# A change to a kernel

A Trainium2 kernel in raw Bass. Each change is traced through the code before it is run; then its result is given, and at the end why.

## The inputs

From the reference program:

~~~python
D_MODEL = 1024
BATCH = 1
SEQ = 512
DEPTH = 1
MIX_WIDTH = D_MODEL
ATTN_WIDTH = D_MODEL // 2
GDN_WIDTH = MIX_WIDTH - ATTN_WIDTH
DIFF_HEAD_DIM = 128
DIFF_QK_DIM = DIFF_HEAD_DIM // 2
DIFF_HEADS = ATTN_WIDTH // DIFF_HEAD_DIM
ATTN_BLOCK = 128
GDN_HEAD_DIM = 128
GDN_HEADS = GDN_WIDTH // GDN_HEAD_DIM
CONV_WIDTH = 4
GDN_CHUNK = 64
IN_COLS = 3 * ATTN_WIDTH + 4 * GDN_WIDTH + 2 * GDN_HEADS
N_KEYS = 128
N_EXPERTS = N_KEYS * N_KEYS
PEER_HEADS = 8
PEER_TOPK = 16
PEER_KEY_DIM = 256
PEER_HALF = PEER_KEY_DIM // 2
PEER_BLOCK = 128
MOD_CHUNKS = 6
NORM_EPS = 1e-6
NEG_INF = -1e30
kernel_name = "hymba_diffattn_gdn_peer_layer"
_drawn_inputs = setup_inputs
def setup_inputs(seed: int = 0) -> dict:
    key = jax.random.key(seed)
    ks = jax.random.split(key, 24)
    D = D_MODEL
    def nrm(k, shape, scale):
        return jax.random.normal(k, shape, jnp.float32) * scale
    dt = jnp.exp(jax.random.uniform(ks[10], (DEPTH, GDN_HEADS), jnp.float32,
                                    minval=math.log(1e-3), maxval=math.log(1e-1)))
    return {
        "x": nrm(ks[0], (BATCH, SEQ, D), 1.0),
        "c": nrm(ks[1], (BATCH, D), 1.0),
        "w_mod": nrm(ks[2], (DEPTH, D, MOD_CHUNKS * D), 0.5 * D ** -0.5),
        "b_mod": nrm(ks[3], (DEPTH, MOD_CHUNKS * D), 0.01),
        "pre_mix_gain": 1.0 + nrm(ks[4], (DEPTH, D), 0.02),
        "post_mix_gain": 1.0 + nrm(ks[5], (DEPTH, D), 0.02),
        "pre_ffn_gain": 1.0 + nrm(ks[6], (DEPTH, D), 0.02),
        "post_ffn_gain": 1.0 + nrm(ks[7], (DEPTH, D), 0.02),
        "w_in": nrm(ks[8], (DEPTH, D, IN_COLS), D ** -0.5),
        "conv_w": nrm(ks[9], (DEPTH, CONV_WIDTH, 3 * GDN_WIDTH), CONV_WIDTH ** -0.5),
        "a_log": jnp.log(jax.random.uniform(ks[11], (DEPTH, GDN_HEADS), jnp.float32,
                                             minval=1.0, maxval=16.0)),
        "dt_bias": dt + jnp.log(-jnp.expm1(-dt)),
        "lambda_q1": nrm(ks[12], (DEPTH, DIFF_QK_DIM), 0.1),
        "lambda_k1": nrm(ks[13], (DEPTH, DIFF_QK_DIM), 0.1),
        "lambda_q2": nrm(ks[14], (DEPTH, DIFF_QK_DIM), 0.1),
        "lambda_k2": nrm(ks[15], (DEPTH, DIFF_QK_DIM), 0.1),
        "attn_norm_gain": 1.0 + nrm(ks[16], (DEPTH, DIFF_HEAD_DIM), 0.02),
        "gdn_norm_gain": 1.0 + nrm(ks[17], (DEPTH, GDN_HEAD_DIM), 0.02),
        "w_out": nrm(ks[18], (DEPTH, MIX_WIDTH, D), MIX_WIDTH ** -0.5),
        "w_query": nrm(ks[19], (DEPTH, D, PEER_HEADS * PEER_KEY_DIM), D ** -0.5),
        "sub_keys": nrm(ks[20], (DEPTH, PEER_HEADS, 2, N_KEYS, PEER_HALF), PEER_HALF ** -0.5),
        "expert_down": nrm(ks[21], (DEPTH, N_EXPERTS, D), D ** -0.5),
        "expert_up": nrm(ks[22], (DEPTH, N_EXPERTS, D), D ** -0.5),
    }
def setup_inputs(seed=0):
    import zlib
    import numpy as np
    out = dict(_drawn_inputs(seed))
    spreads = {}
    factors = {'post_ffn_gain': 8.0, 'lambda_q2': 4.591, 'gdn_norm_gain': 3.018}
    for name, (base, spread) in spreads.items():
        noise = np.random.default_rng([zlib.crc32(name.encode()), seed]).standard_normal(out[name].shape)
        drawn = base * np.exp(spread * noise) if base else spread * noise
        out[name] = __import__('jax').numpy.asarray(drawn.astype(out[name].dtype))
    for name, factor in factors.items():
        out[name] = (out[name] * factor).astype(out[name].dtype)
    return out
~~~

## The kernel

This version passes the check below. Parts that the changes do not touch are left out, as marked.

~~~python
import math
from contextlib import ExitStack
import concourse.bass as bass
from concourse import mybir
F32 = mybir.dt.float32
F32R = mybir.dt.float32r
BF16 = mybir.dt.bfloat16
I32 = mybir.dt.int32
U32 = mybir.dt.uint32
ALU = mybir.AluOpType
ACT = mybir.ActivationFunctionType
AX_X = mybir.AxisListType.X
P = 128
D = 1024
SEQ = 512
KD = D // P
NB = SEQ // P
H = 4
HD = 128
QK = 64
CH = 64
NCH = SEQ // CH
EPS = 1e-6
NEG = -1e30
LOWEST = -3.4e38
LAMBDA_INIT = 0.8 - 0.6 * math.exp(0.0)
# ... lines 27 to 29 left out
T_VA, T_Z, T_KQ, T_GDN, T_OUT, T_QUERY = 0, 4, 8, 16, 28, 36
SLOT0 = T_KQ + 2
N_MOD = 48
# ... lines 33 to 42 left out
OH = 4
TOK4 = 4
def mod_order(m):
# ... lines 46 to 52 stand in the diff
    x1_dram = nc.dram_tensor("x1_scratch", (NB, P, D), F32).ap()
    with ExitStack() as ctx:
        def sem(name):
            return ctx.enter_context(nc.semaphore(name))
        cursor = [17408]
        def at(name, shape, dt, offset=None):
            size = 2 if dt == BF16 else 4
            for n in shape[1:]:
                size *= n
            offset = cursor[0] if offset is None else offset
            cursor[0] = offset + (size + 31) // 32 * 32
            assert cursor[0] <= 229344, (name, cursor[0])
            return nc.alloc_sbuf_tensor_at(name, shape, dt, offset=offset)
# ... lines 66 to 74 left out
        gate_m = at("gate_m", [P, D], F32)
        gate_f = at("gate_f", [P, D], F32)
# ... lines 77 to 80 left out
        act_hi = at("act_hi", [P, KD, SEQ], F32R)
        act_lo = at("act_lo", [P, KD, SEQ], F32R)
# ... lines 83 to 85 left out
        kdec = at("kdec", [P, NB, 512], F32)
        modx = at("modx", [P, 4, D], F32, phase)
        l2r = at("l2r", [P, 8, SEQ], F32, phase)
        modr = at("modr", [P, 4, D], F32)
        onat = at("onat", [P, NB, D], F32, cursor[0] - 4 * D * 4)
# ... lines 91 to 94 left out
        osq = at("osq", [P, NB * D], F32, kq)
        va = at("va", [P, NB, 512], F32)
        zs = at("zs", [P, NB, 512], F32)
        qkvT = at("qkvT", [P, 12, SEQ], F32)
# ... lines 99 to 101 left out
        TT = at("TT", [P, NB, 512], F32)
        PM = at("PM", [P, NB, 512], F32)
        after_t = cursor[0]
        bias = at("bias", [P, 2, 512], F32, t_base)
# ... lines 106 to 110 left out
        vbeta = at("vbeta", [P, NB, 512], F32, after_t)
        c_row = at("c_row", [P, D], F32, after_t + D * 4)
        masks = at("masks", [P, 10, P], F32)
        state = at("state", [P, 512], F32)
        vnew = at("vnew", [P, 512], F32)
        ones = at("ones", [P, P], F32, cursor[0] - 512 * 4)
        mrow = at("mrow", [P, 576], F32, cursor[0] + 3 * P * 4)
# ... lines 118 to 121 left out
        baT = at("baT", [8, SEQ], F32, kq + 2 * H * SEQ * 4 - SEQ * 4)
        baw_hi = at("baw_hi", [P, KD, 8], F32R, after_t + 2048)
        baw_lo = at("baw_lo", [P, KD, 8], F32R)
        xij = at("xij", [P, 2, P], I32, after_t)
        LT = at("LT", [P, NB, 512], F32, acts)
# ... lines 127 to 141 stand in the diff
        ssq = small[:, 4:8]
        rstd = small[:, 8:12]
        ssq2 = small[:, 32:40]
# ... lines 145 to 154 stand in the diff
        cursor[0] = phase
        S = at("S", [P, NB, 2 * PH, P], F32)
        stage = at("stage", [P, P, P], F32)
        keys = at("keys", [P, 2 * PH, P], F32, cursor[0] - P * P * 4)
        qTs = at("qTs", [P, 2, SEQ], F32)
        hfl2 = at("hfl2", [P, 2, SEQ], F32)
        cursor[0] = phase + (32 + 64) * 1024
# ... lines 162 to 164 left out
        cursor[0] = cand_at + OH * TOK4 * 2 * P * 4
# ... lines 166 to 182 left out
        cursor[0] = phase
# ... lines 184 to 199 left out
        s_modu = sem("mod_used")
# ... lines 201 to 213 left out
        s_silu = sem("silu_done")
# ... lines 215 to 223 left out
        s_sq = sem("qk_squares")
        s_l2 = sem("qk_norm_sums")
        s_l2r = sem("qk_norm_roots")
# ... lines 227 to 231 left out
        s_mx = sem("attn_max")
# ... lines 233 to 235 left out
        s_ptc = sem("attn_transposed_copied")
# ... lines 237 to 244 left out
        s_row = sem("gdn_decay_rows")
        s_du = sem("gdn_decay_args")
        s_de = sem("gdn_decay_exp")
        s_kg = sem("gdn_grams")
# ... lines 249 to 255 left out
        s_pp = sem("inv_P")
        s_pc = sem("inv_P_copied")
        s_tt = sem("inv_update")
# ... lines 259 to 270 stand in the diff
        s_omr = sem("head_roots")
        s_on = sem("heads_normed")
        s_oT = sem("o_transposed")
        s_ohi = sem("o_hi")
        s_olo = sem("o_lo")
# ... lines 276 to 310 left out
        def _(sp):
            dq = sp.dma_start
            dq(c_row[:], c.partition_broadcast(P)).then_inc(s_crow, 16)
            for b in range(NB):
                dq(xn[:, b, :], x[b]).then_inc(s_x, 16)
            for dst, src in [(gaincol[:], gain_cols), (modbcol[:], mod_bias_col), (baw[:], ba_w)]:
                dq(dst, src).then_inc(s_c, 16)
            def load_mod(m):
                if m >= 4:
                    sp.wait_ge(s_modu, m - 3)
                if m == 16:
                    sp.wait_ge(s_xT, KD)
                ring = modr if m < 16 else modx
                dq(ring[:, m % 4, :], mod_tiles[m]).then_inc(s_modl[m % 4], 16)
            def load_raw(n, src):
                if n >= RAW:
                    sp.wait_ge(s_lo, n - RAW + 1)
                dq(raw[:, n % RAW, :], src).then_inc(s_raw[n % RAW], 16)
            for m in range(16):
                load_mod(m)
# ... lines 331 to 337 stand in the diff
                dq(dst, src).then_inc(s_hc, 16)
            for n in range(4, T_OUT):
                load_raw(n, in_tiles[n])
                for m in range(2 * n + 8, min(2 * n + 10, N_MOD)):
# ... lines 342 to 348 stand in the diff
                load_raw(T_QUERY + n, query_tiles[n])
            sp.wait_ge(s_x1, NB)
            for b in range(NB):
                dq(x1_dram[b], xn[:, b, :]).then_inc(s_x1o, 16)
            sp.wait_ge(s_hlo, 2 * KD)
            sp.wait_ge(s_x1o, 16 * NB)
            dq(keys[:], keys_t).then_inc(s_key, 16)
# ... lines 356 to 359 left out
            def down_tiles(t0, count, gates_of=None):
                with sp.Fori(0, count // 4) as i:
                    for j in range(4):
                        t = i * 4 + (t0 + j)
                        sp.wait_ge(s_act, t + 1)
                        dq(act_dram[t], aout[:, j % 2, :]).then_inc(s_ast[j % 2], 16)
                        sp.wait_ge(s_lo, t + (T_DOWN + AHEAD - RAW + 1))
# ... lines 367 to 373 left out
            for b in range(NB):
# ... lines 375 to 378 left out
                sp.wait_ge(s_gev, RING + 32 * (b + 1))
                down_tiles(START[b] + BUILD + lead, STORE, b)
            done = START[b] + BUILD + STORE
            sp.wait_ge(s_gst, 16 * STORE * NB)
            for r in range(2):
                sp.wait_ge(s_ast[r], 16 * (done // 2))
# ... lines 385 to 405 left out
            for b in range(NB):
                sp.wait_ge(s_yo, b + 1)
                dq(out[b], yo[:, b, :]).then_inc(s_out, 16)
            sp.wait_ge(s_out, 16 * NB)
        @block.gpsimd
        def _(pool):
# ... lines 412 to 426 left out
            def lo(n, j):
                pool.wait_ge(s_hi, n + 1)
                g.tensor_tensor(wlo[:, j % SPLIT, :], raw[:, j % RAW, :],
                                whi[:, j % SPLIT, :].bitcast(F32), ALU.subtract).then_inc(s_lo, 1)
            def lows(t0, t1):
                with pool.Fori(0, (t1 - t0) // RAW) as i:
                    for j in range(RAW):
                        lo(i * RAW + (t0 + j), t0 + j)
            def lows_and_onehots(t0, b):
                with pool.Fori(0, BUILD // RAW) as i:
                    for j in range(RAW):
                        lo(i * RAW + (t0 + j), t0 + j)
                        for r in range(2):
                            slot = 2 * j + r
                            pool.wait_ge(s_oh, i * 8 + (32 * b + slot + 1))
                            tok = bass.ds(i * 32 + slot * TOK4, TOK4)
                            g.tensor_tensor(ohI[:, slot % OH * TOK4:(slot % OH + 1) * TOK4, 1, :],
# ... lines 444 to 451 stand in the diff
                lows_and_onehots(t, b)
                lows(t + BUILD, t + BUILD + REST[b])
            lows(t + BUILD + REST[b], T_ALL - 3)
# ... lines 455 to 457 left out
        def _(act):
            sc = nc.scalar
            def hi(n):
# ... lines 461 to 463 left out
                sc.copy(whi[:, n % SPLIT, :], raw[:, n % RAW, :]).then_inc(s_hi, 1)
# ... lines 465 to 467 left out
            for b in range(NB):
                sc.activation(qkvT[:, 0:2, :], xn[:, b, :].rearrange("p (a n) -> p a n", a=2),
                              ACT.Square, accum_out=ssq[:, b:b + 1]).then_inc(s_ssq, 1)
                act.wait_ge(s_ssq, b + 1)
            act.wait_ge(s_msq, 1)
            sc.activation(rstd, rstd, ACT.Sqrt).then_inc(s_rt, 1)
            act.wait_ge(s_c, 16 * 3)
            sc.copy(baw_hi[:], baw[:]).then_inc(s_bas, 1)
            act.wait_ge(s_xij, 1)
            def shifted(half, buf):
                for k in range(KD + 1):
                    if k < KD:
                        act.wait_ge(s_xT, KD * half + k + 1)
                        act.wait_ge(s_cols, k // 2 + 1 if half == 0 else 5)
                        if k >= 2:
                            act.wait_ge(s_hlo, KD * half + k - 1)
                        sc.activation(buf[:, k % 2, :], bank[(6, 0)[half] + k % 2][:], ACT.Identity,
                                      bias=bcol[:, half, k:k + 1],
                                      scale=acol[:, half, k:k + 1]).then_inc(s_hf, 1)
                    if k >= 1:
                        act.wait_ge(s_hf, KD * half + k)
# ... lines 489 to 502 left out
            def kq_copy(n):
                act.wait_ge(s_used, n + 1)
                h = (n - T_KQ) // 2
                dst, scale = (qaT, QK ** -0.5) if (n - T_KQ) % 2 else (kaT, 1.0)
                sc.mul(dst[:, h, :], bank[n % 2][:], scale).then_inc(s_kq, 1)
# ... lines 508 to 512 left out
            sc.activation(lam[:, 0:2], lam[:, 0:2], ACT.Exp).then_inc(s_lame, 1)
# ... lines 514 to 518 left out
            sc.activation(g16(G_SP), g16(G_SP), ACT.Ln, bias=1.0).then_inc(s_g1e, 1)
            def exps(i):
                act.wait_ge(s_mx, i + 1)
                n = (i % NB + 1) * P
                for m in range(2):
                    last = sc.activation(pr[:, i % 2, m, 0:n], pr[:, i % 2, m, 0:n], ACT.Exp,
                                         bias=asm[:, i % 2, 2 + m:3 + m],
                                         accum_out=asm[:, i % 2, 4 + m:5 + m])
                last.then_inc(s_ex, 1)
            def copy_t(i):
# ... lines 529 to 532 left out
                sc.copy(pT[:, i % 2, 0:n], bank[6][:, 0:n]).then_inc(s_ptc, 1)
            for s in range(T_OUT - SLOT0):
# ... lines 535 to 537 left out
                if s < H * NB:
                    exps(s)
                if 1 <= s <= H * NB:
                    copy_t(s - 1)
                if s in (10, 14):
                    g = (s - 10) // 4
# ... lines 544 to 556 stand in the diff
            for t in range(NB):
                act.wait_ge(s_du, t + 1)
                sc.activation(QKT[:, t, :], QKT[:, t, :], ACT.Exp)
                last = sc.activation(LM[:, t, :], LM[:, t, :], ACT.Exp, scale=-1.0)
                if t == NB - 1:
                    sc.activation(g16(G_EXP), g16(G_CUM), ACT.Exp)
# ... lines 563 to 568 stand in the diff
                act.wait_ge(s_LT, t + 1)
                sc.copy(LT[:, t, :], bank[4 + t % 2][:]).then_inc(s_LTc, 1)
            for k in range(1, 6):
                for t in range(NB):
                    n = (k - 1) * NB + t
                    act.wait_ge(s_pp, n + 1)
                    if k > 1:
                        act.wait_ge(s_tt, n - NB + 1)
                    sc.copy(PM[:, t, :], bank[t % 2][:]).then_inc(s_pc, 1)
            for t in range(NB):
# ... lines 579 to 594 stand in the diff
            for b in range(NB):
                for half in range(2):
                    last = sc.activation(osq[:, (2 * b + half) * 512:(2 * b + half + 1) * 512],
                                         bank[4 * half + b][:], ACT.Square,
                                         accum_out=ssq2[:, 2 * b + half:2 * b + half + 1])
# ... lines 600 to 602 left out
            sc.activation(rstd, rstd, ACT.Sqrt).then_inc(s_rt, 1)
            hi(T_QUERY)
            hi(T_QUERY + 1)
            for b in range(NB):
                act.wait_ge(s_x1, b + 1)
                last = sc.activation(osq[:, b * D:(b + 1) * D], xn[:, b, :], ACT.Square,
                                     accum_out=ssq[:, b:b + 1])
            last.then_inc(s_ssq, 1)
            act.wait_ge(s_msq, 3)
            sc.activation(rstd, rstd, ACT.Sqrt).then_inc(s_rt, 1)
            shifted(1, hfl2)
            for n in range(16):
# ... lines 615 to 617 left out
                sc.copy(qTs[:, n % 2, :], bank[n % 4][:]).then_inc(s_qT, 1)
                hi(T_QUERY + n + 2)
            def down_tiles(t0, count, b=None, first=0):
                def one(i, j, unguarded=False):
# ... lines 622 to 625 left out
                    sc.copy(whi[:, j % SPLIT, :], raw[:, slot, :]).then_inc(s_hi, 1)
# ... lines 627 to 693 left out
        def _(pe):
            mm = nc.tensor.matmul
# ... lines 696 to 746 left out
            def scores(i):
# ... lines 748 to 754 left out
                if i >= 2:
                    pe.wait_ge(s_mx, i - 1)
# ... lines 757 to 761 left out
            def transposes(i):
                pe.wait_ge(s_pd, i + 1)
                if i >= 1:
                    pe.wait_ge(s_ptc, i)
# ... lines 766 to 769 left out
            def values(i):
                h, b = divmod(i, NB)
                pe.wait_ge(s_ptc, i + 1)
                if i >= 1:
                    pe.wait_ge(s_oa, i)
                for j in range(b + 1):
# ... lines 776 to 781 stand in the diff
                if n - 2 < T_GDN:
                    pe.wait_ge(s_kq, n - 2 - T_KQ + 1)
                else:
                    pe.wait_ge(s_conv, n - 2 - T_GDN + 1)
                column_tile(n % SPLIT, bank[n % 2])
                if s < H * NB:
                    scores(s)
                if 1 <= s <= H * NB:
# ... lines 790 to 816 stand in the diff
                if t >= 2:
                    pe.wait_ge(s_L, t - 1)
                for h in range(H):
                    mm(bank[4 + t % 2][:, hs(h)], qkvT[:, 4 + h, blk(t)], qkvT[:, 4 + h, blk(t)],
                       start=True, stop=True)
                for h in range(H):
                    last = mm(bank[6 + t % 2][:, hs(h)], qkvT[:, 4 + h, blk(t)], qkvT[:, h, blk(t)],
                              start=True, stop=True)
                last.then_inc(s_kg, 1)
# ... lines 826 to 833 left out
            pe.wait_ge(s_silu, 3)
# ... lines 835 to 869 left out
            for t in range(NB):
# ... lines 871 to 881 left out
                last.then_inc(s_uw, 1)
# ... lines 883 to 890 left out
            for c in range(NCH):
                t = c // 2
                r = slice(CH * (c % 2), CH * (c % 2) + CH)
                tok = slice(c * CH, (c + 1) * CH)
                pe.wait_ge(s_st, c + 1)
                for h in range(H):
# ... lines 897 to 922 stand in the diff
                    last = nc.tensor.transpose(bank[6 + k % 2][:, blk(b)], onat[:, b, blk(k)], ident[:])
                last.then_inc(s_oT, 1)
            pe.wait_ge(s_olo, KD)
            for n in range(T_OUT, T_QUERY):
                split_wait(n)
                natural_tile(n % SPLIT, n % 4, bank[0:4] if n < T_OUT + 4 else bank[4:8])
# ... lines 929 to 989 left out
            def up_tile(t, j, start, stop):
                pe.wait_ge(s_lo, t + (T_UP + 1))
                pe.wait_ge(s_clo, t + 1)
                for b in range(NB):
                    a = blk(b)
                    for half in range(2):
                        w = slice(half * 512, (half + 1) * 512)
                        o = bank[2 * b + half][:]
                        mm(o, chi[:, j % 2, a], whi[:, j % SPLIT, w], start=start, stop=False,
                           skip_group_check=True)
                        mm(o, chi[:, j % 2, a], wlo[:, j % SPLIT, w], start=False, stop=False,
                           skip_group_check=True)
                        last = mm(o, clo[:, j % 2, a], whi[:, j % SPLIT, w], start=False, stop=stop,
                                  skip_group_check=True)
# ... lines 1004 to 1014 left out
        def _(dve):
            v = nc.vector
            tt, ts, stt = v.tensor_tensor, v.tensor_scalar, v.scalar_tensor_tensor
            def bc(ap16, t):
                return ap16[:, 4 * t:4 * t + 4].unsqueeze(2).to_broadcast([P, H, P])
# ... lines 1020 to 1082 left out
            def low(half, k, buf):
                dve.wait_ge(s_hhi, KD * half + k + 1)
                tt(act_lo[:, k, :], buf[:, k % 2, :], act_hi[:, k, :].bitcast(F32),
                   ALU.subtract).then_inc(s_hlo, 1)
# ... lines 1087 to 1097 left out
            tt(baw_lo[:], baw[:], baw_hi[:].bitcast(F32), ALU.subtract).then_inc(s_bas, 1)
            for m in range(16, 28):
                mod_tile(m)
            def conv(n):
# ... lines 1102 to 1105 left out
                for j in (2, 1, 0):
                    s = 3 - j
                    v.drain()
                    last = stt(out=o[:, s:], in0=ps[:, 0:SEQ - s], scalar=conv_w[:, n, j:j + 1],
                               in1=o[:, s:], op0=ALU.mult, op1=ALU.add)
                last.then_inc(s_conv, 1)
            dve.wait_ge(s_hc, 16 * 5)
            l64 = lam_in.rearrange("p (a n) -> p a n", a=4)
            for m in range(2):
# ... lines 1115 to 1121 stand in the diff
                mod_tile(m)
            dve.wait_ge(s_lame, 1)
            tt(lam[:, 2:3], lam[:, 0:1], lam[:, 1:2], ALU.subtract)
            v.drain()
            ts(lam[:, 2:3], lam[:, 2:3], LAMBDA_INIT, -1.0, ALU.add, ALU.mult)
# ... lines 1127 to 1158 left out
            def difference(i):
# ... lines 1160 to 1167 left out
                stt(out=pr[:, i % 2, 0, 0:n], in0=pr[:, i % 2, 1, 0:n], scalar=a[:, 1:2],
                    in1=pr[:, i % 2, 0, 0:n], op0=ALU.mult, op1=ALU.add).then_inc(s_pd, 1)
            def attn_out(i):
                h, b = divmod(i, NB)
                dve.wait_ge(s_av, i + 1)
                v.tensor_copy(onat[:, b, h * HD:(h + 1) * HD],
                              bank[7][:, 0:HD]).then_inc(s_oa, 1)
# ... lines 1175 to 1189 left out
            v.tensor_copy(gB[:], g16(G_LOG).unsqueeze(2).to_broadcast([P, 16, P])).then_inc(s_gB, 1)
            dve.wait_ge(s_gc, 1)
            v.tensor_copy(g16(G_CUM), bank[7][:, 0:16]).then_inc(s_gcc, 1)
            v.memset(state[:], 0.0).then_inc(s_st, 1)
            v.drain()
# ... lines 1195 to 1221 stand in the diff
                tt(by_head(LM[:, t, :]), by_head(LM[:, t, :]), bc(g16(G_BETA), t),
                   ALU.mult).then_inc(s_L, 1)
                v.drain()
                tt(by_head(PM[:, t, :]), by_head(LM[:, t, :]), mask4(M_FIRST), ALU.mult)
                v.drain()
                tt(by_head(Tm[:, t, :]), ident[:].unsqueeze(1).to_broadcast([P, H, P]),
                   by_head(PM[:, t, :]), ALU.subtract)
            tt(g16(G_BEXP), g16(G_BETA), g16(G_EXP), ALU.mult)
            v.drain()
            for t in range(NB):
# ... lines 1232 to 1234 left out
                tt(by_head(TT[:, t, :]), ident[:].unsqueeze(1).to_broadcast([P, H, P]),
                   by_head(PM[:, t, :]), ALU.subtract).then_inc(s_td, 1)
# ... lines 1237 to 1242 left out
            def masked(n):
# ... lines 1244 to 1246 left out
                tt(by_head(LM[:, t, :]), by_head(LT[:, t, :]), mask4(MT + 1 + k), ALU.mult).then_inc(s_lm, 1)
            def updated(n):
# ... lines 1249 to 1252 left out
                tt(TT[:, t, :], TT[:, t, :], bank[4 + t % 2][:], ALU.subtract).then_inc(s_td, 1)
# ... lines 1254 to 1256 left out
                scaled_vk(t)
            for n in range(5 * NB):
                updated(n)
# ... lines 1260 to 1310 stand in the diff
            ts(rstd, rstd, 1.0 / D, EPS, ALU.mult, ALU.add).then_inc(s_msq, 1)
            inverse_root(2)
            dve.wait_ge(s_xr, 16 * NB)
            for b in range(NB):
                for half in range(2):
                    w = slice(half * 512, (half + 1) * 512)
                    stt(out=xs2[:, b, w], in0=bank[4 * half + b][:], scalar=rstd[:, b:b + 1],
                        in1=gate_m[:, w], op0=ALU.mult, op1=ALU.mult)
                v.drain()
                tt(xn[:, b, :], xn[:, b, :], xs2[:, b, :], ALU.add).then_inc(s_x1, 1)
            dve.wait_ge(s_ssq, NB + 2)
            ts(rstd, ssq, 1.0 / D, EPS, ALU.mult, ALU.add).then_inc(s_msq, 1)
# ... lines 1323 to 1349 left out
            def staged(q0, tok):
                dve.wait_ge(s_glo, q0 + 2)
                for s in range(2):
                    for u2 in range(2):
                        ps = bank[4 + 2 * s + u2][:].rearrange("p (t c i) -> p t c i", t=2, c=2)
                        first = tok + (s * TOK4 + u2 * 2)
# ... lines 1356 to 1359 left out
            def retrieve(b):
# ... lines 1361 to 1386 left out
                for m, (op, arg) in enumerate([(ALU.logical_shift_right, 4), (ALU.bitwise_and, 15)]):
# ... lines 1388 to 1394 left out
                    half = topf[:].rearrange("p (h c) k -> p h c k", c=2)[:, :, m, :]
# ... lines 1396 to 1413 left out
            def onehots(b):
                def one(i, r, free):
                    if free:
                        staged(i * OH + (32 * b + r - OH), i * (OH * TOK4) + (r - OH) * TOK4)
                    def spread(row, s):
                        tok = bass.ds(i * (OH * TOK4) + (r + s) * TOK4, TOK4)
# ... lines 1420 to 1469 left out
            for b in range(NB):
# ... lines 1471 to 1475 left out
                tt(yo[:, b, :], yo[:, b, :], x1[:, b, :], ALU.add).then_inc(s_yo, 1)
def kernel(**inputs):
# ... lines 1478 to 1497 left out
    arrays = {
# ... lines 1499 to 1502 left out
        "gain_cols": np.concatenate([a["pre_mix_gain"], a["pre_ffn_gain"], a["post_mix_gain"],
                                     a["post_ffn_gain"]]).reshape(4, KD, P).transpose(2, 0, 1),
        "in_tiles": np.concatenate([natural_tiles(va), natural_tiles(z),
                                    np.stack([column_tiles(ka), column_tiles(qa)], 1).reshape(8, P, D),
                                    column_tiles(qkv)]),
        "ba_w": ba.reshape(KD, P, 2 * H).transpose(1, 0, 2),
        "conv_col": a["conv_w"][0].reshape(4, 12, P).transpose(2, 1, 0).reshape(P, 48),
# ... lines 1510 to 1516 stand in the diff
        "expert_tiles": np.concatenate([down, up]),
    }
    nc = bacc.Bacc("TRN2", target_bir_lowering=False, num_devices=1)
    feed, args = {}, []
    for name, v in arrays.items():
        v = np.ascontiguousarray(v)
# ... lines 1523 to 1528 left out
~~~

## The check

Each version is built for the chip and then run in the instruction-level simulator with its race detector on. The run must end, and the outputs must be finite and agree with the reference within bounds. A version can fail by a data race, a semaphore race, a deadlock, NaN or inf, wrong values, a read of memory that it has not written, or a refusal by the build. The simulator fills memory that was never written with NaN and refuses most reads of bytes that still belong to an earlier tile. The race detector takes semaphore waits and drains, with what follows from them, as order. Queue order serves between TensorE's matmuls and transposes, except in the row-tile case below; on another engine it does not order a compute instruction's write after an earlier compute instruction's read, whatever the distance. It also counts as data races, when nothing orders them, two engines on one PSUM bank and 32-partition quadrant, reads included; two matmuls from different row tiles of one tiling mode into one bank and quadrant; and two Pool instructions in which different Q7 cores both read or both write the same 16 partitions, the cores being counted from each operand's start partition. A wait on an engine's compute instruction covers its earlier compute instructions. Most reads of SBUF or PSUM bytes last written under another tensor's name are refused, padding included.

## Change 1, to the kernel above

~~~diff
--- before.py
+++ after.py
@@ -46,7 +46,7 @@
     half, r = divmod(m, 24)
     return (3 * half + r % 2, r // 2) if r < 16 else (3 * half + 2, r - 16)
 def build(nc, x, c, mod_tiles, mod_bias_col, gain_cols, in_tiles,
-          ba_w, conv_col, a_log, dt_bias, lambdas, head_gains, out_tiles, query_tiles, keys_t,
+          ba_w, conv_col, a_log, dt_bias, lambdas, head_gain_cols, out_tiles, query_tiles, keys_t,
           expert_tiles, out):
     act_dram = nc.dram_tensor("act_scratch", (N_TILES, P, SEQ), F32).ap()
     gate_dram = nc.dram_tensor("gate_scratch", (N_TILES, P, SEQ), F32).ap()
@@ -127,15 +127,16 @@
         LM = at("LM", [P, NB, 512], F32)
         QKT = at("QKT", [P, NB, 512], F32)
         wT = at("wT", [P, NB, 512], F32)
+        egT = at("egT", [P, NB, 512], F32, cursor[0] - NB * 512 * 4)
         gB = at("gB", [P, 16, P], F32, cursor[0] - NB * 512 * 4)
+        carried = vbeta[:, 0, :]
         M_INCL, M_STRICT, M_U, M_FIRST, MT = 0, 1, 2, 3, 4
         def mask4(m):
             return masks[:, m, :].unsqueeze(1).to_broadcast([P, H, P])
         def by_head(ap):
             return ap.rearrange("p (h n) -> p h n", h=H)
         conv_w = mrow[:, 0:48].rearrange("p (n j) -> p n j", n=12)
-        again = mrow[:, 48:176]
-        ggain = mrow[:, 176:304]
+        hgain = mrow[:, 48:50]
         lam_in = mrow[:, 304:560]
         lam = mrow[:, 560:564]
         eps_t = small[:, 0:1]
@@ -145,10 +146,13 @@
         asm = small[:, 40:52].rearrange("p (s v) -> p s v", s=2)
         mark = small[:, 56:57]
         G_BETA, G_Y, G_AY, G_SP, G_CUM, G_EXP, G_DEC, G_BEXP, G_LOG = range(9)
+        SUM_BANK = [2, 3, 4, 5, 6, 4, 5, 6]
         def g16(i):
             return gsm[:, 16 * i:16 * i + 16]
         g_last = gsm[:, 144:176]
         o_ms = gsm[:, 176:208]
+        def heads(g0):
+            return o_ms.rearrange("p (b g) -> p b g", b=NB)[:, :, g0:g0 + 4]
         alog4 = gsm[:, 208:212]
         dt4 = gsm[:, 212:216]
         bank = [ctx.enter_context(nc.psum_tensor(f"bank{i}", [P, 512], F32)) for i in range(8)]
@@ -259,12 +263,21 @@
         s_td = sem("inv_T_ready")
         s_uw = sem("gdn_uw")
         s_uwc = sem("gdn_uw_copied")
-        s_st0 = sem("scan_state_cleared")
+        s_arg = sem("gdn_decay_differences")
+        s_mk = sem("gdn_decays_masked")
+        s_qg = sem("q_decayed")
+        s_car = sem("scan_state_decayed")
+        s_osq = sem("gdn_head_squares")
+        s_asq = sem("attn_head_squares")
+        s_ams = sem("attn_mean_squares")
+        s_amr = sem("attn_head_roots")
+        s_amd = sem("attn_inverse_roots")
+        s_ona = sem("attn_heads_normed")
         s_wS = sem("scan_wS")
         s_qS = sem("scan_qS")
         s_vn = sem("scan_vnew")
         s_kv = sem("scan_kv")
-        s_qkv = sem("scan_qkv")
+        s_qkv = sem("scan_outputs")
         s_st = sem("scan_state")
         s_oc = sem("scan_out_copied")
         s_oms = sem("head_mean_squares")
@@ -331,7 +344,7 @@
                 if m in (5, 7, 9, 11):
                     load_raw((m - 5) // 2, in_tiles[(m - 5) // 2])
             for dst, src in [(mrow[:, 0:48], conv_col),
-                             (mrow[:, 48:304], head_gains.partition_broadcast(P)),
+                             (hgain, head_gain_cols),
                              (alog4, a_log.partition_broadcast(P)),
                              (dt4, dt_bias.partition_broadcast(P)),
                              (lam_in, lambdas.partition_broadcast(P))]:
@@ -342,7 +355,7 @@
                     load_mod(m)
             for n in range(8):
                 load_raw(T_OUT + n, out_tiles[n])
-            sp.wait_ge(s_on, 1)
+            sp.wait_ge(s_on, NB)
             for b in range(NB):
                 dq(xn[:, b, :], x[b]).then_inc(s_xr, 16)
             for n in range(4):
@@ -444,8 +457,42 @@
                                             ohE(b, slot % OH),
                                             pickT[:, 3, tok].unsqueeze(2).to_broadcast([P, TOK4, P]),
                                             ALU.mult).then_inc(s_ohl, 1)
+            def by_head(ap):
+                return ap.rearrange("p (h n) -> p h n", h=H)
+            lows(0, T_OUT)
+            for t in range(NB):
+                pool.wait_ge(s_arg, t + 1)
+                g.tensor_tensor(by_head(LM[:, t, :]), by_head(QKT[:, t, :]), mask4(M_INCL), ALU.mult)
+                g.drain()
+                g.tensor_tensor(by_head(QKT[:, t, :]), by_head(QKT[:, t, :]), mask4(M_U),
+                                ALU.mult).then_inc(s_du, 1)
+            for t in range(NB):
+                pool.wait_ge(s_de, t + 1)
+                g.tensor_tensor(by_head(LM[:, t, :]), by_head(LM[:, t, :]), mask4(M_STRICT),
+                                ALU.mult).then_inc(s_mk, 1)
+                g.tensor_tensor(by_head(QKT[:, t, :]), by_head(QKT[:, t, :]), mask4(M_U),
+                                ALU.mult).then_inc(s_mk, 1)
+            pool.wait_ge(s_kg, NB)
+            pool.wait_ge(s_de, NB + 1)
+            for t in range(NB):
+                q = qkvT[:, 0:H, t * P:(t + 1) * P]
+                last = g.tensor_tensor(q, q, by_head(egT[:, t, :]), ALU.mult)
+            last.then_inc(s_qg, 1)
+            pool.wait_ge(s_uw, NB)
+            for c in range(NCH - 1):
+                pool.wait_ge(s_st, c + 1)
+                g.tensor_tensor(by_head(carried), by_head(state[:]),
+                                g_last[:, 4 * c:4 * c + 4].unsqueeze(2).to_broadcast([P, H, P]),
+                                ALU.mult).then_inc(s_car, 1)
+                if c >= 3:
+                    b = c - 3
+                    if b == 0:
+                        pool.wait_ge(s_amd, 1)
+                    o = by_head(onat[:, b, 0:512])
+                    g.tensor_tensor(o, o, o_ms[:, 8 * b:8 * b + 4].unsqueeze(2).to_broadcast([P, H, P]),
+                                    ALU.mult).then_inc(s_ona, 1)
             first = T_DOWN + LEAD
-            lows(0, first)
+            lows(T_OUT, first)
             lo(first, first)
             for b in range(NB):
                 t = T_DOWN + START[b] + 1
@@ -544,13 +591,14 @@
                     act.wait_ge(s_conv, 4 * g + 4)
                     sc.activation(qkvT[:, 4 * g:4 * g + 4, :], qkvT[:, 4 * g:4 * g + 4, :],
                                   ACT.Silu).then_inc(s_silu, 1)
-            act.wait_ge(s_modu, N_MOD)
-            act.wait_ge(s_silu, 2)
-            for n in range(8):
-                sc.activation(l2r[:, n, :], qkvT[:, n, :], ACT.Square).then_inc(s_sq, 1)
+                    if g == 0:
+                        act.wait_ge(s_modu, N_MOD)
+                    act.wait_ge(s_silu, g + 1)
+                    for n in range(4 * g, 4 * g + 4):
+                        sc.activation(l2r[:, n, :], qkvT[:, n, :], ACT.Square).then_inc(s_sq, 1)
             for n in range(8):
                 act.wait_ge(s_l2, n + 1)
-                sc.activation(l2r[:, n, :], bank[4 + n % 3][:], ACT.Ln, bias=eps_t).then_inc(s_l2r, 1)
+                sc.activation(l2r[:, n, :], bank[SUM_BANK[n]][:], ACT.Ln, bias=eps_t).then_inc(s_l2r, 1)
             for n in range(8):
                 act.wait_ge(s_l2r, n + 1)
                 sc.activation(l2r[:, n, :], l2r[:, n, :], ACT.Exp, scale=-0.5).then_inc(s_l2e, 1)
@@ -563,6 +611,10 @@
                     sc.activation(g16(G_DEC), g16(G_DEC), ACT.Exp)
                     last = sc.activation(g_last, g_last, ACT.Exp)
                 last.then_inc(s_de, 1)
+            act.wait_ge(s_row, NB)
+            for t in range(NB):
+                last = sc.activation(egT[:, t, :], bank[t][:], ACT.Exp)
+            last.then_inc(s_de, 1)
             act.wait_ge(s_conv, 12)
             sc.activation(qkvT[:, 8:12, :], qkvT[:, 8:12, :], ACT.Silu).then_inc(s_silu, 1)
             for t in range(NB):
@@ -579,16 +631,44 @@
                 act.wait_ge(s_uw, t + 1)
                 sc.copy(u[:, t, :], bank[2 * (t % 2)][:])
                 sc.copy(wT[:, t, :], bank[2 * (t % 2) + 1][:]).then_inc(s_uwc, 1)
-            for g, dst in enumerate((gate_m, gate_f)):
+            def gate_copy(g):
                 act.wait_ge(s_gsp, g + 1)
                 for half in range(2):
-                    last = sc.copy(dst[:, half * 512:(half + 1) * 512], bank[6 + half][:])
+                    last = sc.copy((gate_m, gate_f)[g][:, half * 512:(half + 1) * 512], bank[6 + half][:])
                 last.then_inc(s_gate, 1)
-            act.wait_ge(s_oms, 1)
-            sc.activation(o_ms, o_ms, ACT.Sqrt).then_inc(s_omr, 1)
+            def head_squares(b, g0):
+                for g in range(g0, g0 + H):
+                    last = sc.activation(TT[:, b, (g % H) * HD:(g % H + 1) * HD],
+                                         onat[:, b, g * HD:(g + 1) * HD], ACT.Square,
+                                         accum_out=o_ms[:, 8 * b + g:8 * b + g + 1])
+                return last
+            gate_copy(0)
+            for b in range(NB):
+                last = head_squares(b, 0)
+            last.then_inc(s_asq, 1)
+            sc.drain()
+            for c in range(NCH):
+                t = c // 2
+                r = slice(CH * (c % 2), CH * (c % 2) + CH)
+                act.wait_ge(s_qkv, c + 1)
+                sc.copy(onat[r, t, 512:1024], bank[2 + c % 2][r, :]).then_inc(s_oc, 1)
+                if c == 0:
+                    gate_copy(1)
+                if c % 2:
+                    act.wait_ge(s_oc, c + 1)
+                    head_squares(t, H).then_inc(s_osq, 1)
+                if c == 1:
+                    act.wait_ge(s_ams, 1)
+                    sc.activation(heads(0), heads(0), ACT.Sqrt).then_inc(s_amr, 1)
+                if c >= 2 and c % 2 == 0 or c == NCH - 1:
+                    n = t if c == NCH - 1 else t - 1
+                    act.wait_ge(s_oms, n + 1)
+                    rows = o_ms[:, 8 * n + 4:8 * n + 8]
+                    sc.activation(rows, rows, ACT.Sqrt).then_inc(s_omr, 1)
             for k in range(KD):
                 act.wait_ge(s_oT, k + 1)
-                sc.copy(act_hi[:, k, :], bank[6 + k % 2][:]).then_inc(s_ohi, 1)
+                g = hgain[:, k // 4:k // 4 + 1]
+                sc.activation(act_hi[:, k, :], bank[6 + k % 2][:], ACT.Copy, scale=g).then_inc(s_ohi, 1)
             for n in range(T_OUT + 2, T_QUERY):
                 hi(n)
             act.wait_ge(s_used, T_QUERY)
@@ -776,6 +856,15 @@
                     last = mm(bank[7][:, 0:HD], pT[:, i % 2, j * P:(j + 1) * P],
                               va[:, j, h * HD:(h + 1) * HD], start=(j == 0), stop=(j == b))
                 last.then_inc(s_av, 1)
+            def norm_sums(n):
+                pe.wait_ge(s_sq, n + 1)
+                if n < 4:
+                    pe.wait_ge(s_mx, 15 + n // 2)
+                elif n == 4:
+                    pe.wait_ge(s_ptc, H * NB)
+                else:
+                    pe.wait_ge(s_l2r, n - 2)
+                mm(bank[SUM_BANK[n]][:], ones[:], l2r[:, n, :], start=True, stop=True).then_inc(s_l2, 1)
             for s in range(T_OUT - SLOT0):
                 n = SLOT0 + s
                 split_wait(n)
@@ -790,27 +879,25 @@
                     transposes(s - 1)
                 if 2 <= s <= H * NB + 1:
                     values(s - 2)
+                if s == H * NB + 1:
+                    for n2 in range(4):
+                        norm_sums(n2)
             def blk(t):
                 return slice(t * P, (t + 1) * P)
             def hs(h):
                 return slice(h * HD, (h + 1) * HD)
-            def norm_sums(n):
-                pe.wait_ge(s_sq, n + 1)
-                if n >= 3:
-                    pe.wait_ge(s_l2r, n - 2)
-                mm(bank[4 + n % 3][:], ones[:], l2r[:, n, :], start=True, stop=True).then_inc(s_l2, 1)
-            for n in range(3):
+            for n in range(4, 7):
                 norm_sums(n)
             pe.wait_ge(s_oa, H * NB)
             pe.wait_ge(s_gB, 1)
             mm(bank[7][:, 0:16], masks[:, M_U, :], g16(G_LOG), start=True, stop=True).then_inc(s_gc, 1)
             pe.wait_ge(s_conv, 12)
+            pe.wait_ge(s_l2r, 2)
             for t in range(NB):
                 for h in range(H):
                     last = mm(bank[t][:, hs(h)], gB[:, 4 * t + h, :], masks[:, M_U, :], start=True, stop=True)
                 last.then_inc(s_row, 1)
-            for n in range(3, 8):
-                norm_sums(n)
+            norm_sums(7)
             pe.wait_ge(s_l2n, 8)
             pe.wait_ge(s_gcc, 1)
             for t in range(NB):
@@ -897,26 +984,32 @@
                     off = h * HD + CH * (c % 2)
                     last = mm(bank[0][r, hs(h)], wT[:, t, off:off + CH], state[:, hs(h)], start=True, stop=True)
                 last.then_inc(s_wS, 1)
+                if c == 0:
+                    pe.wait_ge(s_qg, 1)
                 if c >= 2:
                     pe.wait_ge(s_oc, c - 1)
                 for h in range(H):
-                    last = mm(bank[2 + c % 2][r, hs(h)], qkvT[:, h, tok], state[:, hs(h)], start=True, stop=True)
-                last.then_inc(s_qS, 1)
+                    mm(bank[2 + c % 2][r, hs(h)], qkvT[:, h, tok], state[:, hs(h)], start=True, stop=False,
+                       skip_group_check=True)
                 pe.wait_ge(s_vn, c + 1)
-                for h in range(H):
-                    last = mm(bank[1][:, hs(h)], kdec[r, t, hs(h)], vnew[r, hs(h)], start=True, stop=True)
-                last.then_inc(s_kv, 1)
+                if c < NCH - 1:
+                    for h in range(H):
+                        last = mm(bank[1][:, hs(h)], kdec[r, t, hs(h)], vnew[r, hs(h)], start=True, stop=True)
+                    last.then_inc(s_kv, 1)
                 for h in range(H):
                     off = h * HD + CH * (c % 2)
-                    last = mm(bank[4 + c % 2][r, hs(h)], QKT[r, t, off:off + CH], vnew[r, hs(h)],
-                              start=True, stop=True)
+                    last = mm(bank[2 + c % 2][r, hs(h)], QKT[r, t, off:off + CH], vnew[r, hs(h)],
+                              start=False, stop=True, skip_group_check=True)
                 last.then_inc(s_qkv, 1)
                 if c == 0:
                     pe.wait_ge(s_gate, 1)
                     gate_row(1)
             pe.wait_ge(s_gate, 2)
-            pe.wait_ge(s_on, 1)
             for k in range(KD):
+                if k == 0:
+                    pe.wait_ge(s_ona, NB)
+                if k == 4:
+                    pe.wait_ge(s_on, NB)
                 if k >= 2:
                     pe.wait_ge(s_olo, k - 1)
                 for b in range(NB):
@@ -1115,7 +1208,7 @@
                 tt(l64[:, m, :], l64[:, m, :], l64[:, 2 + m, :], ALU.mult)
             v.drain()
             v.tensor_reduce(lam[:, 0:2], l64[:, 0:2, :], AX_X, ALU.add).then_inc(s_lam, 1)
-            ts(again, again, 1.0 - LAMBDA_INIT, None, ALU.mult)
+            ts(hgain[:, 0:1], hgain[:, 0:1], 1.0 - LAMBDA_INIT, None, ALU.mult)
             dve.wait_ge(s_baT, 1)
             v.tensor_copy(baT[:], bank[2][0:8, :]).then_inc(s_bac, 1)
             for m in range(28, 36):
@@ -1195,27 +1288,20 @@
             for t in range(NB):
                 dve.wait_ge(s_row, t + 1)
                 row = by_head(bank[t][:])
-                tt(by_head(QKT[:, t, :]), row, bc(g16(G_CUM), t), ALU.subtract)
                 for s in range(2):
                     r = slice(CH * s, CH * (s + 1))
                     tt(g16(G_DEC)[r, 4 * t:4 * t + 4], row[r, :, CH * s + CH - 1],
                        g16(G_CUM)[r, 4 * t:4 * t + 4], ALU.subtract)
                     c = 2 * t + s
                     v.tensor_copy(g_last[:, 4 * c:4 * c + 4], row[:, :, CH * s + CH - 1])
-                v.drain()
-                tt(by_head(LM[:, t, :]), by_head(QKT[:, t, :]), mask4(M_INCL), ALU.mult)
-                v.drain()
-                tt(by_head(QKT[:, t, :]), by_head(QKT[:, t, :]), mask4(M_U), ALU.mult).then_inc(s_du, 1)
+                tt(by_head(QKT[:, t, :]), row, bc(g16(G_CUM), t), ALU.subtract).then_inc(s_arg, 1)
             for n in range(8):
                 dve.wait_ge(s_l2e, n + 1)
                 stt(out=qkvT[:, n, :], in0=qkvT[:, n, :], scalar=HD ** -0.5 if n < 4 else 1.0,
                     in1=l2r[:, n, :], op0=ALU.mult, op1=ALU.mult).then_inc(s_l2n, 1)
             for t in range(NB):
-                dve.wait_ge(s_de, t + 1)
-                tt(by_head(LM[:, t, :]), by_head(LM[:, t, :]), mask4(M_STRICT), ALU.mult)
-                tt(by_head(QKT[:, t, :]), by_head(QKT[:, t, :]), mask4(M_U), ALU.mult)
-                v.drain()
                 dve.wait_ge(s_kg, t + 1)
+                dve.wait_ge(s_mk, 2 * t + 2)
                 tt(LM[:, t, :], LM[:, t, :], bank[4 + t % 2][:], ALU.mult)
                 tt(QKT[:, t, :], QKT[:, t, :], bank[6 + t % 2][:], ALU.mult)
                 v.drain()
@@ -1260,51 +1346,45 @@
                 if n + NB < 5 * NB:
                     v.drain()
                     masked(n + NB)
-            def chunk_out(c):
-                t = c // 2
-                r = slice(CH * (c % 2), CH * (c % 2) + CH)
-                o = onat[r, t, 512:1024]
-                dve.wait_ge(s_qkv, c + 1)
-                tt(by_head(o), by_head(bank[2 + c % 2][r, :]),
-                   g16(G_EXP)[r, 4 * t:4 * t + 4].unsqueeze(2).to_broadcast([CH, H, P]), ALU.mult)
-                v.drain()
-                tt(o, o, bank[4 + c % 2][r, :], ALU.add).then_inc(s_oc, 1)
+            def mean_squares(t):
+                dve.wait_ge(s_osq, t + 1)
+                rows = o_ms[:, 8 * t + 4:8 * t + 8]
+                ts(rows, rows, 1.0 / HD, EPS, ALU.mult, ALU.add).then_inc(s_oms, 1)
+            def normed_heads(t):
+                dve.wait_ge(s_omr, t + 1)
+                rows = o_ms[:, 8 * t + 4:8 * t + 8]
+                o = onat[:, t, 512:1024]
+                v.reciprocal(rows, rows)
+                tt(o, o, zs[:, t, :], ALU.mult)
+                v.drain()
+                tt(by_head(o), by_head(o), rows.unsqueeze(2).to_broadcast([P, H, P]),
+                   ALU.mult).then_inc(s_on, 1)
             dve.wait_ge(s_uwc, NB)
             for c in range(NCH):
                 t = c // 2
                 r = slice(CH * (c % 2), CH * (c % 2) + CH)
                 dve.wait_ge(s_wS, c + 1)
                 tt(vnew[r, :], u[r, t, :], bank[0][r, :], ALU.subtract).then_inc(s_vn, 1)
-                dve.wait_ge(s_qS, c + 1)
-                tt(by_head(state[:]), by_head(state[:]),
-                   g_last[:, 4 * c:4 * c + 4].unsqueeze(2).to_broadcast([P, H, P]), ALU.mult)
-                v.drain()
-                dve.wait_ge(s_kv, c + 1)
-                tt(state[:], state[:], bank[1][:], ALU.add).then_inc(s_st, 1)
-                chunk_out(c)
-            v.drain()
-            of = onat[:].rearrange("p b n -> p (b n)")
-            o32 = of.rearrange("p (m n) -> p m n", n=HD)
-            tt(osq[:], of, of, ALU.mult)
-            v.drain()
-            v.tensor_reduce(o_ms, osq[:].rearrange("p (m n) -> p m n", n=HD), AX_X, ALU.add)
-            v.drain()
-            ts(o_ms, o_ms, 1.0 / HD, EPS, ALU.mult, ALU.add).then_inc(s_oms, 1)
-            dve.wait_ge(s_omr, 1)
-            v.reciprocal(o_ms, o_ms)
-            v.drain()
-            tt(o32, o32, o_ms.unsqueeze(2).to_broadcast([P, 32, HD]), ALU.mult)
-            v.drain()
-            o4 = onat[:].rearrange("p b (m n) -> p b m n", n=HD)
-            for b in range(NB):
-                tt(o4[:, b, 0:4, :], o4[:, b, 0:4, :], again.unsqueeze(1).to_broadcast([P, 4, HD]), ALU.mult)
-                tt(o4[:, b, 4:8, :], o4[:, b, 4:8, :], ggain.unsqueeze(1).to_broadcast([P, 4, HD]), ALU.mult)
-            v.drain()
-            tt(onat[:, :, 512:1024], onat[:, :, 512:1024], zs[:], ALU.mult).then_inc(s_on, 1)
+                if c == 1:
+                    dve.wait_ge(s_asq, 1)
+                    ts(heads(0), heads(0), 1.0 / HD, EPS, ALU.mult, ALU.add).then_inc(s_ams, 1)
+                if c == 2:
+                    dve.wait_ge(s_amr, 1)
+                    v.reciprocal(heads(0), heads(0)).then_inc(s_amd, 1)
+                if c >= 2 and c % 2 == 0:
+                    mean_squares(t - 1)
+                if c < NCH - 1:
+                    dve.wait_ge(s_car, c + 1)
+                    dve.wait_ge(s_kv, c + 1)
+                    tt(state[:], carried, bank[1][:], ALU.add).then_inc(s_st, 1)
+                if c >= 2 and c % 2 == 0:
+                    normed_heads(t - 1)
+            mean_squares(NB - 1)
+            normed_heads(NB - 1)
             for k in range(KD):
                 dve.wait_ge(s_ohi, k + 1)
-                tt(act_lo[:, k, :], bank[6 + k % 2][:], act_hi[:, k, :].bitcast(F32),
-                   ALU.subtract).then_inc(s_olo, 1)
+                stt(out=act_lo[:, k, :], in0=bank[6 + k % 2][:], scalar=hgain[:, k // 4:k // 4 + 1],
+                    in1=act_hi[:, k, :].bitcast(F32), op0=ALU.mult, op1=ALU.subtract).then_inc(s_olo, 1)
             dve.wait_ge(s_ssq, NB + 1)
             v.tensor_reduce(rstd, ssq2.rearrange("p (b a) -> p b a", a=2), AX_X, ALU.add)
             v.drain()
@@ -1510,7 +1590,7 @@
         "a_log": a["a_log"][0],
         "dt_bias": a["dt_bias"][0],
         "lambdas": np.concatenate([a[f"lambda_{n}"][0] for n in ("q1", "q2", "k1", "k2")]),
-        "head_gains": np.concatenate([a["attn_norm_gain"][0], a["gdn_norm_gain"][0]]),
+        "head_gain_cols": np.stack([a["attn_norm_gain"][0], a["gdn_norm_gain"][0]], 1),
         "out_tiles": natural_tiles(a["w_out"][0]),
         "query_tiles": column_tiles(a["w_query"][0]),
         "keys_t": a["sub_keys"][0].reshape(2 * PH, P, P).transpose(2, 0, 1),
~~~

### Trace

1. The diff, in order:
- `head_gains` becomes `head_gain_cols`, loaded into `hgain = mrow[:, 48:50]`.
- `egT` is placed at `cursor[0] - NB * 512 * 4`, and `carried = vbeta[:, 0, :]`.
- `SUM_BANK`, `heads(g0)` and new semaphores are added.
- The `xn` reload waits `s_on` at NB.
- Pool takes over the decay masks, q times `egT`, the state decay and the attention head scaling.
- ACT moves its squares earlier, writes `egT`, splits `gate_copy`, copies scan outputs, and squares heads into `TT`.
- PE moves `norm_sums` and accumulates the scan's two products in bank `2 + c % 2`.
- DVE loses masks, decay and chunk sums, and gains per-block normalisation.
- Gains become per-partition scales on `act_hi` and `act_lo`.

2. `hgain`: the fifth-count wait `dve.wait_ge(s_hc, 16 * 5)` still matches five DMAs. DVE scales column 0 after it. After the transposes partitions are head columns, so `k // 4` selects attention (0) or GDN (1). The layout `np.stack(..., 1)` gives [128, 2]. ACT's read follows the DVE write through many later DVE semaphores. Closed.

3. `norm_sums`: n = 0, 1 go to banks 2, 3 after `s_mx` 15; n = 2, 3 go to banks 4, 5 after `s_mx` 16; n = 4 uses bank 6 after `s_ptc` 16. n = 5 waits `s_l2r` 3, the reader of bank 4; n = 6 waits 4; n = 7 waits 5, the reader of bank 6. The row matmuls refill banks 2, 3 after `s_l2r` 2. The score-to-bank mapping is in omitted lines, but the waits fit alternating pairs.

4. Can ACT stall at s = 10 on `s_modu` 48? SP loads m = 46, 47 at n = 19, whose raw tile is before ACT's tile at n = 20. The DVE slots for those tiles are in omitted lines, so this stays undecided and does not carry the verdict.

5. Pool masks: DVE posts `s_arg` after `QKT`, `G_DEC` and `g_last`. Pool writes `LM`, drains, rewrites `QKT`, and posts `s_du`. ACT exponentiates and posts `s_de`. Pool's two `s_mk` per t match `2 * t + 2` on DVE (2, 4, 6, 8). ACT reads `bank[t]` for `egT` after `s_du` 4, which covers the DVE reads of the same banks, so no two readers collide there.

6. `egT` bytes: `wT` was just placed with 8192 bytes, so `cursor[0] - 8192` is the start of `wT`; `egT` ends where `wT` ends, and `gB` is placed on the same bytes. ACT's `egT` write follows `s_row` 4, hence PE's last `gB` reads. Pool reads it after `pool.wait_ge(s_de, NB + 1)`, that is 5, under the name `egT`. The write and the first read are ordered.

7. What orders Pool's read of `egT` before the next write to those bytes? The next writer is ACT: `act.wait_ge(s_uw, t + 1)`, then `sc.copy(wT[:, t, :], ...)`. Pool's reader posts only `s_qg`, after t = 3. Its sole printed waiter is PE at `if c == 0: pe.wait_ge(s_qg, 1)`, inside the scan, after every `s_uw`.

8. Could another chain cover it? Before `wT`, ACT waits `s_conv`, `s_LT`, `s_pp`, `s_tt` and `s_uw`, from PE and DVE. DVE's last wait on Pool there is `s_mk`, posted before the `egT` multiplies. Pool's later posts are `s_car` (needs `s_uw` 4 first), `s_ona`, `s_ohl`, and `s_lo` above 28, which come after Pool's own `pool.wait_ge(s_uw, NB)`. An omitted wait on any of those ahead of `s_uw` would be a cycle, and omitted lines are unchanged, so they cannot name the new `s_qg`. For t = 0, ACT writes `wT[:, 0, :]` after `s_uw` 1 with Pool's read of `egT[:, 0, :]` unordered. Likely elapsed time separates them, yet no semaphore does. This is a write-after-read race across two engines.

9. The scan on PE: for c = 1, bank 3, partitions 64–127, four matmuls of `qkvT[:, h, tok]` with `start=True`, one per 128-column head. Then four of `QKT` with `start=False`. Does the second set add? The Trainium skill's PSUM page says a `first_mm` matmul clears the bits of the whole 2 KiB bank on each quadrant written. Head 3's start therefore clears the bits of heads 0, 1, 2. The `start=False` matmuls of heads 0–2 overwrite, dropping the state's part; head 3 alone adds. At c = 0 the state is zero and nothing is lost; from c = 1 to 7 three heads lose that term. `skip_group_check=True` silences the group check. So values are wrong as well, with finite numbers.

10. Scan state: `s_st` is 1 from the memset. For c = 0 Pool waits 1, writes `carried`, posts `s_car` 1; DVE waits it and `s_kv` 1, adds bank 1, posts `s_st` 2. PE's reads of `state` precede `s_kv`. At c = 6 `s_car` reaches 7 and `s_st` 8; c = 7 skips both, and PE's last wait is 8. Pool's rewrite of `carried` follows the DVE read through `s_st`. The `vbeta` readers are PE's, closed by `s_uw` 4.

11. Head norms: ACT's `o_ms` columns are disjoint by block. `s_oms` is posted at c = 2, 4, 6 and once after, with ACT waiting 1, 2, 3, 4. `s_osq` reaches 4 at c = 7. At c = 1 ACT waits `s_ams`, which DVE posts after `vnew` of c = 1; DVE's `s_amr` at c = 2 follows. No cycle appears. ACT's `TT` scratch follows PE's uses through `s_uw`, and `sc.drain()` separates its two passes.

12. Pool's `s_ona` runs at c = 3 to 6 for b = 0 to 3, after `s_amd`, and PE waits 4 before transposing attention columns. GDN columns wait `s_on` 4. Gate reads of banks 6, 7 end by `s_gate` 2.

13. Weighing: step 9 gives wrong values, but only visible when outputs are compared. Step 8's missing order holds on every schedule and is met during the run, before the comparison. The forecast is a data race between Pool's `egT` reads and ACT's `wT` copies, with wrong values behind it.

Verdict before the run: it fails with a data race (chance of passing: 3 in 100).

### Result

The version failed with a data race.

~~~text
RaceCondition: Single-core race (core 0)
WRITE(wT_106) without proper synchronization with prior op READ(egT_107) which is Pool instruction #59, but this WRITE is only synchronized with Pool instructions through #58.
Prior Instruction I-1707 :  PL TensorTensor wait:S[gdn_decay_exp]>=5 out=[dt.float32@qkvT_77_set:[[6144, 128], [512, 4], [1, 128]]] in=[dt.float32@qkvT_77_set:[[6144, 128], [512, 4], [1, 128]], dt.float32@egT_107_set:[[2048, 128], [1, 512]]] op=AluOpType.mult 
Current Instruction I-2740 : ACT TensorCopy out=[dt.float32@wT_106_set:[[2048, 128], [1, 512]]] in=[dt.float32@bank1_set:[[512, 128], [1, 512]]]  update:S[gdn_uw_copied]++1
~~~

## Trying a fix

Steps 6 to 8 found this: Pool #59, released at `gdn_decay_exp` 5, reads `egT_107`, while I-2740 writes `wT_106` on the same bytes, ordered only through Pool #58. ACT needs `s_qg` before its first `wT` copy. Step 9's lost head sums need mending too: each head's group must close before the next start.

~~~diff
--- before.py
+++ after.py
@@ -629,4 +629,6 @@
                     sc.copy(PM[:, t, :], bank[t % 2][:]).then_inc(s_pc, 1)
             for t in range(NB):
+                if t == 0:
+                    act.wait_ge(s_qg, 1)
                 act.wait_ge(s_uw, t + 1)
                 sc.copy(u[:, t, :], bank[2 * (t % 2)][:])
@@ -989,17 +991,16 @@
                 if c >= 2:
                     pe.wait_ge(s_oc, c - 1)
+                pe.wait_ge(s_vn, c + 1)
                 for h in range(H):
+                    off = h * HD + CH * (c % 2)
                     mm(bank[2 + c % 2][r, hs(h)], qkvT[:, h, tok], state[:, hs(h)], start=True, stop=False,
                        skip_group_check=True)
-                pe.wait_ge(s_vn, c + 1)
+                    last = mm(bank[2 + c % 2][r, hs(h)], QKT[r, t, off:off + CH], vnew[r, hs(h)],
+                              start=False, stop=True, skip_group_check=True)
+                last.then_inc(s_qkv, 1)
                 if c < NCH - 1:
                     for h in range(H):
                         last = mm(bank[1][:, hs(h)], kdec[r, t, hs(h)], vnew[r, hs(h)], start=True, stop=True)
                     last.then_inc(s_kv, 1)
-                for h in range(H):
-                    off = h * HD + CH * (c % 2)
-                    last = mm(bank[2 + c % 2][r, hs(h)], QKT[r, t, off:off + CH], vnew[r, hs(h)],
-                              start=False, stop=True, skip_group_check=True)
-                last.then_inc(s_qkv, 1)
                 if c == 0:
                     pe.wait_ge(s_gate, 1)
~~~

`s_qg` follows all four `egT` reads and needs nothing that ACT posts after `s_de` 5, so the wait adds no cycle. Each head now adds its second product before another start clears bits; `s_kv` still follows every read of `state`, and all semaphore counts stay. The remaining risks are a fault in the later scan or normalisation that the race hid, and the mix of 128-row and 64-row matmuls in one bank, which the failing version already had. Chance of passing: 80 in 100.

The patched version passed the check.

The patched version passed the check; it was not run on a chip. The `s_qg` wait cures the ordering fault. The second hunk was not tested alone. It gives up issuing the `qkvT` products before `s_vn`, and puts the `kdec` products behind the outputs.

"must close before the next start" is too strong: `start=True` on head 0 alone would also serve. "`s_kv` still follows every read of `state`" holds for PE; Pool's read is covered by `s_car`.

## Why change 1 failed

The deciding rule is the check's: across engines only semaphores and drains, with what follows from them, give order. Before the change there was no `egT`; the shared bytes held `gB`, read by PE, and ACT's wait on PE's later `s_uw` covered those reads.

The second hunk rests on the Trainium skill's PSUM page, by which a start clears written-bits and not data: a head whose two products are done keeps its sum when the next head starts.

The skill's architecture page calls unsynchronised access to one memory a real hazard, so a chip is exposed to the race too, though corruption was not run.

The trace in hindsight. Steps 6 to 8 decided the race and hold. Step 8's claim that no other chain exists, step 4's doubt and step 3's score banks rested partly on left-out lines; the message bears out the first, and the patched version showed neither a deadlock nor a bank race in the simulator.

Step 9's second fault, lost state terms in three heads from c = 1, was never shown by a run: the race stopped the failing version first, and the patched version no longer has the order of matmuls that causes it. No step examined `ACT.Copy` with a per-partition scale; the patched version keeps it and passed.

To carry over. When a new buffer is laid over an existing one and its reader is on another engine than the next writer of those bytes, check that this writer waits on that reader's completion, directly or through a chain. The check asks for such an order, by a semaphore or a drain, on one engine too, unless that engine is TensorE, and there too in the row-tile case. A semaphore awaited only by a third engine after it has signalled the writer gives no such order. When one fault is found, mend the others that the trace predicts too, since the first can stop the run before they show.
